# A change to a kernel

A Trainium2 kernel in raw Bass. Each change is traced through the code before it is run; then its result is given, and at the end why.

## The inputs

From the reference program:

~~~python
D_MODEL = 1024
BATCH = 1
SEQ = 512
DEPTH = 2
A_HEADS = 4
A_HEAD_DIM = 64
A_WIDTH = A_HEADS * 2 * A_HEAD_DIM
Q_BLOCK = 128
B_WIDTH = 512
B_GROUPS = 4
B_GROUP_DIM = B_WIDTH // B_GROUPS
B_CHUNK = 128
C_HEADS = 8
C_HEAD_DIM = 64
C_WIDTH = C_HEADS * C_HEAD_DIM
C_PATTERNS = ((128, 1), (512, 4), (2048, 16))
C_BLOCK = 128
N_BRANCH = 3
BRANCH_WIDTH = 512
IN_COLS = 4 * A_WIDTH + 3 * B_WIDTH + 4 * C_WIDTH + N_BRANCH * D_MODEL
ROPE_THETA = 500000.0
ROPE_FRAC = 4
EPS = 1e-6
HEAD_DIM = 64
GROUP_HEADS = 4
GROUP_WIDTH = GROUP_HEADS * HEAD_DIM
N_GROUPS = 4
MIX_WIDTH = N_GROUPS * GROUP_WIDTH
BLOCK = 128
NEG_INF = -1e30
FOX_H = GROUP_HEADS
FOX_BIAS_INIT = 3.0
MLA_H = GROUP_HEADS
MLA_Q_RANK = D_MODEL // 4
MLA_KV_RANK = D_MODEL // 8
MLA_NOPE = HEAD_DIM
MLA_ROPE = HEAD_DIM // 2
MLA_V = HEAD_DIM
ROPE_THETA_2 = 10000.0
SB_H = GROUP_HEADS
SWA_H = GROUP_HEADS
SWA_KV_H = 2
WINDOW = 128
D_FF = ((8 * D_MODEL + 767) // 768) * 256
ALPHA = (2.0 * DEPTH) ** 0.25
def setup_inputs(seed=0):
    out = dict(first_inputs(seed))
    for name, value in second_inputs(seed + 1).items():
        if name != "x":
            out[name + "_2"] = value
    return out
def setup_inputs(seed=0):
    import zlib
    import numpy as np
    out = dict(_drawn_inputs(seed))
    spreads = {}
    factors = {'lam_k1': 2.705,
     'lam_q2': 2.928,
     'subln_g': 3.949,
     'sgu_ln_g': 7.19,
     'sgu_ln_b': 8.0,
     'fox_b_f_2': 64.0,
     'mla_g_q_2': 8.0,
     'mla_g_kv_2': 7.242,
     'swa_sinks_2': 7.216,
     'mix_g_2': 5.257}
    for name, (base, spread) in spreads.items():
        noise = np.random.default_rng([zlib.crc32(name.encode()), seed]).standard_normal(out[name].shape)
        drawn = base * np.exp(spread * noise) if base else spread * noise
        out[name] = __import__('jax').numpy.asarray(drawn.astype(out[name].dtype))
    for name, factor in factors.items():
        out[name] = (out[name] * factor).astype(out[name].dtype)
    return out
~~~

## The kernel

This version passes the check below. Parts that the changes do not touch are left out, as marked.

~~~python
import math
from contextlib import ExitStack
import concourse.bass as bass
from concourse import mybir
F32 = mybir.dt.float32
F32R = mybir.dt.float32r
I32 = mybir.dt.int32
ALU = mybir.AluOpType
ACT = mybir.ActivationFunctionType
AX = mybir.AxisListType
DEPTH = 2
SEQ = 512
D = 1024
P = 128
NB = SEQ // P
KD = D // P
# ... lines 17 to 19 left out
EPS = 1e-6
LN_EPS = 1e-5
ALPHA = (2.0 * DEPTH) ** 0.25
NEG = -(2.0 ** 100)
HD = 64
# ... lines 25 to 31 left out
N_ATT = 8
# ... lines 33 to 38 left out
B2_WO = len(B2_PACKED)
# ... lines 40 to 53 left out
P2_GQ, P2_GKV, P2_MIX, P2_BF, P2_SINK = 0, 2, 3, 11, 12
P2_GIN, P2_BIN, P2_G1, P2_B1 = 16, 24, 32, 40
P2_COLS = 48
COLS = max(P1_COLS, P2_COLS)
# ... lines 58 to 65 left out
    def wait(self, value=None):
        self.eng.wait_ge(self.sem, self.n if value is None else value)
TOTAL1 = {"unit_done": B1_UNITS, "tile_out0": 20 + 3 * KD, "tile_out1": 20 + 3 * KD, "tok_ready": 3 * (NB - 1), "tok_out": 2 * NB,
          "r_ready": 16, "r_out": 16, "rot_loaded0": 64 * N_ATT, "rot_loaded1": 64 * N_ATT, "qk_ready": 2 * N_ATT, "qk_placed": 2 * N_ATT * 32,
          "scores_ready": 64, "max_ready": 64, "probs_ready": 64, "probs_normed": 32, "t_ready": 48, "t_out": 48,
          "pv_done": 32, "o_out": N_ATT, "sq_ready": N_A, "rs_ready": N_A, "z_ready": 4 + N_ATT, "v_ready": NB,
          "vb_ready": 2 * NB, "y_ready": 12, "merged": KD, "stat_ready": 1, "lam_exp": 2}
TOTAL2 = {"unit_done": B2_UNITS, "tile_out0": len(B2_TILES) // 2 + 22, "tile_out1": len(B2_TILES) // 2 + 22,
          "tok_ready": 6 * (NB - 1), "tok_out": 6 * NB, "small_done": 5, "r_ready": 13, "r_out": 13, "rot_loaded0": 128, "rot_loaded1": 128, "qk_ready": 2,
          "scores_ready": 48, "max_ready": 48, "probs_ready": 48, "probs_normed": 24, "t_ready": 48, "t_out": 48,
          "pv_done": 32, "o_out": 8, "sq_ready": 6, "sq_parts": 5, "rs_ready": 6, "y_ready": 8, "sb_scores": 16,
          "sb_ln": 16, "sb_sp": 16, "sb_cum": 16, "sb_sum": 12, "sb_prob": 16, "gate_ln": 1, "gate_ready": 1,
          "latent_ready": 3, "gu_ready": 22}
class Counts:
    def __init__(self, names, stage):
        self.names, self.ones, self.twos = names, min(stage, DEPTH), max(stage - DEPTH, 0)
# ... lines 82 to 84 left out
def program(nc, x_in, pos_in, const_in, mask_in, swa_in, rope2_in, col_in, w_in, row1_in,
            row2_in, out):
    ctx = ExitStack()
    with ctx:
# ... lines 89 to 101 left out
        def sem(name):
            made = ctx.enter_context(nc.semaphore(name))
# ... lines 104 to 111 left out
        act_hi = sb("act_hi", [P, 12, SEQ], F32R)
        act_lo = sb("act_lo", [P, 12, SEQ], F32R)
# ... lines 114 to 123 left out
        colp = sb("colp", [P, COLS])
        small = sb("small", [P, 64])
        ext = [sb(f"ext{i}", [P, SEQ]) for i in range(4)]
# ... lines 127 to 137 left out
        nrm = sb("nrm", [P, SEQ])
        rope_a = sb("rope_a", [P, SEQ])
# ... lines 140 to 145 left out
        hn1 = [sb(f"hn1_{tb}", [P, D], at=addr["act_hi"] + 4 * D * tb) for tb in range(NB)]
# ... lines 147 to 161 left out
        ps = [ctx.enter_context(nc.psum_tensor(f"bank{i}", [P, SEQ], F32)) for i in range(8)]
        PT, S, T, R, O = ps[0:2], ps[2:4], ps[4:6], ps[6], ps[7]
        TOK = ps[2:6]
# ... lines 165 to 171 left out
        sq_tmp = rope_b
        ident = const[:, C_IDENT:C_IDENT + P]
        ones = const[:, C_ONES:C_ONES + P]
# ... lines 175 to 196 left out
        unit_done = sem("unit_done")
# ... lines 198 to 213 left out
        r_ready = sem("r_ready")
        r_out = sem("r_out")
# ... lines 216 to 222 left out
        probs_normed = sem("probs_normed")
        t_ready = sem("t_ready")
        t_out = sem("t_out")
        pv_done = sem("pv_done")
        o_out = sem("o_out")
# ... lines 228 to 232 left out
        y_ready = sem("y_ready")
# ... lines 234 to 244 left out
        sq_parts = sem("sq_parts")
# ... lines 246 to 254 left out
        ENTRY1, ENTRY2, ENTRY_FF = (0, 1), (2, 4), (3, 5)
# ... lines 256 to 280 left out
        def entry_transpose(pe, e, tb, src, halves=(0, 1)):
# ... lines 282 to 294 left out
        def entry_hi(act, e, tb, halves=(0, 1)):
# ... lines 296 to 298 left out
        def entry_lo(dve, e, tb, halves=(0, 1)):
# ... lines 300 to 308 left out
        def rms_scale(dve, e, tb, cols=slice(0, D), ready=norm_in):
            dve.wait_ge(rms_ready, NB * e + tb + 1)
            dst = hn_of(e, tb)[:, cols] if e in ENTRY1 else x[:, tb, cols]
            nc.vector.scalar_tensor_tensor(out=dst, in0=x[:, tb, cols], scalar=small[:, tb:tb + 1], in1=gain_row[:, cols],
                                           op0=ALU.mult, op1=ALU.mult).then_inc(ready, 1)
        def ln_stat(act, st, i, tb):
# ... lines 315 to 317 left out
            st.wait(st(nc.scalar.activation(small[:, 20 + tb:21 + tb], small[:, 16 + tb:17 + tb], ACT.Ln,
                                            scale=1.0 / D, bias=LN_EPS)))
# ... lines 320 to 324 left out
        def ln_scale(dve, i, tb, cols=slice(0, D)):
# ... lines 326 to 328 left out
        def split_wait(pe, n):
            pe.wait_ge(split_done, n + 1)
# ... lines 331 to 334 left out
        def tile_part(pe, n, b, before, ks, kt=KD, mov=None, at=0, done=unit_done):
            m_hi, m_lo = mov if mov else (h_hi, h_lo)
            if 0 in ks:
                split_wait(pe, n)
# ... lines 339 to 347 left out
        def tile_columns(pe, e, n, b, before, part):
            cols = slice(2 * P * part, 2 * P * part + 2 * P)
            if part == 0:
                split_wait(pe, n)
# ... lines 352 to 359 left out
            if part == 1:
                last.then_inc(unit_done, 1)
# ... lines 362 to 367 left out
        def tok_block(n, j, tb, kts, st_hi, st_lo, banks=TOK):
            wh = hi_of(n).rearrange("p (k c) -> p k c", c=SEQ)
            wl = lo_of(n).rearrange("p (k c) -> p k c", c=SEQ)
            cols = slice(tb * P, (tb + 1) * P)
            for k in range(2 * j, min(2 * j + 2, kts)):
                last = mm3(banks[tb][:, :], st_hi[:, k, cols], st_lo[:, k, cols],
                           wh[:, k - 2 * j, :], wl[:, k - 2 * j, :], k == 0, k == kts - 1)
            return last
        def tok_unit(pe, n0, j, units, kts, st_hi, st_lo, before, banks=TOK):
            split_wait(pe, n0 + j)
            for tb in range(NB):
                if j == 0 and before:
                    pe.wait_ge(tok_out, before - NB + tb + 1)
                last = tok_block(n0 + j, j, tb, kts, st_hi, st_lo, banks)
                if j == units - 1 and tb < NB - 1:
                    last.then_inc(tok_ready, 1)
            last.then_inc(unit_done, 1)
# ... lines 385 to 388 left out
        def tok_group_by_block(pe, n0, units, kts, st_hi, st_lo, before, operand, after, banks=TOK):
# ... lines 390 to 393 left out
            split_wait(pe, n0 + units - 1)
            for tb in range(NB):
                for j in range(units - 3, units):
                    last = tok_block(n0 + j, j, tb, kts, st_hi, st_lo, banks)
                    if tb == NB - 1:
                        last.then_inc(unit_done, 1)
# ... lines 400 to 402 left out
        def tok_wait(dve, before, tb, n_end):
            if tb < NB - 1:
                dve.wait_ge(tok_ready, before + tb + 1)
            else:
                dve.wait_ge(unit_done, n_end)
# ... lines 408 to 463 left out
        STEPS = NB * N_ATT
        PARTS, ENDS = {}, {}
        queue = [(name, k) for name in B2_TILES[3:] for k in range(B2_KT.get(name, KD))]
        for step in range(STEPS):
# ... lines 468 to 482 left out
        LATE = {0: "wv", 2: "cq", 4: "ckv", 7: "uv0", 10: "e1", 11: "uv1", 14: "sv0", 18: "e3", 19: "sv1",
                22: "fv0", 26: "e5", 27: "fv1"}
        R2 = {name: i for i, name in enumerate([LATE[step] for step in sorted(LATE)] + ["e7"])}
# ... lines 486 to 491 left out
        assert sum(signal is small_done for signal, _ in DONE.values()) == TOTAL2["small_done"]
        vw_t = ext[3][:, :].rearrange("p (b c) -> p b c", c=P)
        DEST = {"wq0": wq_t[0], "wq1": wq_t[1], "wk": wk_t, "ckv": ckv_t, "cq0": cq_t[0], "cq1": cq_t[1],
# ... lines 495 to 516 left out
        def banks(a, qb):
            if KIND[a] == SB:
                return (S, T)[qb % 2]
            return PT if a == N_ATT - 1 and qb % 2 == 0 else S
        def probs_at(a, qb):
            return sz if KIND[a] == FOX and qb % 2 else prob
        def sb_weights_at(j):
            return pT if j % 2 else (z_t, qr_t)
        def softplus_at(j):
# ... lines 526 to 532 stand in the diff
            return step >= 0 and KIND[step // NB] == SB
        mla_scale = (HD + HD // 2) ** -0.5
        def sync_program(sp):
            def load(n):
                r = TURN[n]
                if r >= RAW:
                    sp.wait_ge(unit_done, RING[r - RAW] + 1)
                sp.dma_start(raw_w[r % RAW][:, :], w_in[n, :, :]).then_inc(raw_loaded[r % RAW], 16)
            def load_extra(e, freed):
                sp.wait_ge(unit_done, freed)
                for i in range(2):
                    n = FIRST_OF[e] + i
                    sp.dma_start(raw_of(n), w_in[n, :, :]).then_inc(extra_loaded[i], 16)
            sp.dma_start(const[:, 0:2 * P], const_in[:, 0:2 * P]).then_inc(ident_loaded, 16)
            sp.dma_start(colp[:, :], col_in[0, :, :]).then_inc(cols_loaded, 16)
# ... lines 548 to 560 left out
            def exchange(dst, src, which, width, half):
                for r in range(0, P, width):
                    for to, of in ((r, r + half), (r + half, r)):
                        sp.dma_start(dst[to:to + half, :], src[of:of + half, :]).then_inc(rot_loaded[which], 16)
# ... lines 565 to 570 left out
            def place1(at, n):
                for f in range(N_ATT):
                    for which, tile in enumerate("qk"):
                        if head_unit(tile, f) == n:
                            sp.wait_ge(qk_ready, at(qk_ready, 2 * f + which + 1))
                            for m in range(2):
                                own, other = slice(HD * m, HD * m + HD), slice(HD * (1 - m), HD * (2 - m))
                                dst = (k_two if which else q_two)[f % 2][m]
                                src = dst if which else q_lo
                                sp.dma_start(dst[other, :].bitcast(F32), src[own, :].bitcast(F32)).then_inc(qk_placed, 16)
# ... lines 581 to 586 left out
            for stage in range(2 * DEPTH):
                layer, n0 = stage % DEPTH, first_unit(stage)
                at = Counts(names, stage)
                for n in range(n0 if stage else RAW, first_unit(stage + 1)):
                    if n not in EXTRA:
                        load(n)
                    if stage < DEPTH:
# ... lines 594 to 599 left out
                        if n == n0 + PARAMS1:
                            sp.dma_start(colp[:, :], col_in[stage + 1, :, :]).then_inc(cols_loaded, 16)
# ... lines 602 to 608 left out
                        continue
                    exchange2(at, n - RAW - n0)
                    if n == n0 + B2_FFN:
                        sp.dma_start(ln_row[:, :], row2_in[layer, 1, :, :]).then_inc(ln_rows_loaded, 16)
# ... lines 613 to 619 stand in the diff
                        sp.dma_start(ln_row[:, :], row2_in[layer, 2, :, :]).then_inc(ln_rows_loaded, 16)
            for tb in range(NB - 1):
                sp.wait_ge(final_ready, tb + 1)
                sp.dma_start(out[tb * P:(tb + 1) * P, :], x[:, tb, :]).then_inc(stored, 16)
# ... lines 624 to 627 left out
        def cast_to(act, n):
            for u in range(cast_units[0], min(n, UNITS - 1) + 1):
                if u in EXTRA:
                    e, i = EXTRA[u]
                    act.wait_ge(extra_loaded[i], 16 * e)
                else:
                    act.wait_ge(raw_loaded[TURN[u] % RAW], 16 * (TURN[u] // RAW + 1))
                nc.scalar.activation(hi_of(u), raw_of(u), ACT.Copy).then_inc(hi_cast, 1)
                cast_units[0] = u + 1
        def split_to(dve, n):
            for u in range(split_units[0], min(n, UNITS - 1) + 1):
                dve.wait_ge(hi_cast, u + 1)
                nc.vector.tensor_tensor(lo_of(u), raw_of(u), hi_of(u).bitcast(F32), ALU.subtract) \
                  .then_inc(split_done, 1)
                split_units[0] = u + 1
        def gain_sums(pe, layer):
            pe.wait_ge(gain_diag_ready, layer + 1)
            diag = gain_diag[layer][:, :, :].rearrange("p k c -> p (k c)")
            for c in range(2):
                nc.tensor.matmul(T[c][:, :], ones, diag[:, SEQ * c:SEQ * (c + 1)], start=True, stop=True).then_inc(gain_summed, 1)
        def gain_copies(act, layer):
            for c in range(2):
                act.wait_ge(gain_summed, 2 * layer + c + 1)
                nc.scalar.activation(gain_row[:, SEQ * c:SEQ * (c + 1)], T[c][:, :], ACT.Copy).then_inc(gain_ready, 1)
# ... lines 652 to 656 left out
        def tensor_block1(pe, layer):
            at, n0, e = Counts(names, layer), layer * B1_UNITS, ENTRY1[layer]
            def v_block(j, tb):
# ... lines 660 to 663 left out
                split_wait(pe, n0 + B1_V + j)
                last = tok_block(n0 + B1_V + j, j, tb, KD, h_hi, h_lo)
                if tb == NB - 1:
                    last.then_inc(unit_done, 1)
# ... lines 668 to 697 left out
            def mix(g):
                pe.wait_ge(vb_ready, at(vb_ready, 2 * NB))
                if g:
                    pe.wait_ge(r_out, at(r_out, g))
# ... lines 702 to 704 left out
                last.then_inc(r_ready, 1)
# ... lines 706 to 714 left out
            def v_transpose(f):
                n = head_unit("v", f)
                pe.wait_ge(tile_out[n % 2], at(tile_out[n % 2], before1(n) + 1))
                pe.wait_ge(r_out, at(r_out, R1["v", f]))
                for b in range(NB):
                    last = nc.tensor.transpose(R[:, b * P:(b + 1) * P], raw_t[0][:, b * P:(b + 1) * P], ident)
                last.then_inc(r_ready, 1)
            def sum_squares(a):
                pe.wait_ge(sq_ready, at(sq_ready, a + 1))
                pe.wait_ge(r_out, at(r_out, R1["sum", a]))
                nc.tensor.matmul(R[:, :], ones, nrm[:, :], start=True, stop=True).then_inc(r_ready, 1)
# ... lines 726 to 741 left out
            def transposes(a, qb):
                pe.wait_ge(probs_normed, at(probs_normed, 4 * a + qb + 1))
# ... lines 744 to 750 left out
            def pv(a, qb):
                if qb == 0:
                    pe.wait_ge(r_out, at(r_out, R1["v", a] + 1))
                    if a:
                        pe.wait_ge(o_out, at(o_out, a))
# ... lines 756 to 767 left out
            def gate_tile(pos, bank, kts, m_hi, m_lo):
                for k in range(kts):
                    j, c = (pos + k) // KD, (pos + k) % KD
                    n = n0 + B1_GATE + j
                    if c == 0:
                        split_wait(pe, n)
# ... lines 774 to 776 left out
                    if c == KD - 1:
                        last.then_inc(unit_done, 1)
# ... lines 779 to 804 left out
            for mm in range(KD):
                if mm == GAIN_TURN and layer + 1 < DEPTH:
                    gain_sums(pe, layer + 1)
                for i in range(3):
# ... lines 809 to 812 left out
                    if mm == 0 and i == 0:
                        pe.wait_ge(y_ready, at(y_ready, 12))
# ... lines 815 to 825 left out
        def scalar_block1(act, st, layer):
# ... lines 827 to 888 left out
            def raw_copy(tile, f):
# ... lines 890 to 897 left out
                nc.scalar.activation(raw_t[tile == "k"][:, :], PT[n % 2][:, :], ACT.Copy,
                                     scale=HD ** -0.5 if tile == "q" else 1.0).then_inc(tile_out[n % 2], 1)
# ... lines 900 to 923 left out
            def softmax_exp(a, qb, m):
                u, nk = 8 * a + 2 * qb + m, (qb + 1) * P
                act.wait_ge(max_ready, at(max_ready, u + 1))
                nc.scalar.activation(prob[m][:, 0:nk], prob[m][:, 0:nk], ACT.Exp, scale=-1.0,
                                     bias=small[:, 24 + 2 * qb + m:25 + 2 * qb + m],
# ... lines 929 to 1010 left out
        def vector_block1(dve, st, layer):
# ... lines 1012 to 1025 left out
            if layer == 0:
# ... lines 1027 to 1042 left out
                st.wait(st(nc.vector.tensor_scalar(rope_b[:, :], rope_a[:, :], -1.0, None, ALU.mult)))
                st.wait(st(nc.vector.tensor_tensor(rope_b[:, :], rope_a[:, :], rope_b[:, :], ALU.max)))
# ... lines 1045 to 1082 left out
            for tb in range(NB):
                st.wait(st(nc.vector.scalar_tensor_tensor(out=ext[tb][:, :], in0=ext[tb][:, :],
# ... lines 1085 to 1088 left out
            def split_y(i):
                st.wait(st(nc.vector.tensor_copy(act_hi[:, i, :], ytmp[:, :])))
                nc.vector.tensor_tensor(act_lo[:, i, :], ytmp[:, :], act_hi[:, i, :].bitcast(F32), ALU.subtract) \
                  .then_inc(y_ready, 1)
            for g in range(4):
# ... lines 1094 to 1097 left out
                dve.wait_ge(r_ready, at(r_ready, g + 1))
                bias = rowp[:, 2 * SEQ + g * P:2 * SEQ + (g + 1) * P].unsqueeze(1).to_broadcast([P, NB, P])
                nc.vector.tensor_tensor(rope_a[:, :].rearrange("p (c t) -> p c t", c=NB),
                                        R[:, :].rearrange("p (c t) -> p c t", c=NB), bias, ALU.add).then_inc(r_out, 1)
                dve.wait_ge(r_out, at(r_out, g + 1))
                dve.wait_ge(tile_out[0], at(tile_out[0], g + 1))
                st.wait(st(nc.vector.scalar_tensor_tensor(out=rope_a[:, :], in0=rope_a[:, :], scalar=0.5, in1=gelu_u[g % 2][:, :],
                                                          op0=ALU.mult, op1=ALU.mult)))
                dve.wait_ge(tile_out[1], at(tile_out[1], g + 1))
                st.wait(st(nc.vector.tensor_tensor(ytmp[:, :], rope_a[:, :], sz[1][:, :], ALU.mult)))
# ... lines 1108 to 1111 left out
            def rotate(tile, f):
# ... lines 1113 to 1121 left out
                st.wait(st(nc.vector.tensor_tensor(rope_a[:, :], rope_a[:, :], rot_t[which][:, :], ALU.add)))
# ... lines 1123 to 1126 left out
                nc.vector.tensor_tensor(lo[:, :], rope_a[:, :], two[0][:, :].bitcast(F32), ALU.subtract).then_inc(qk_ready, 1)
            def row_max(a, qb, m):
                u, nk = 8 * a + 2 * qb + m, (qb + 1) * P
                dve.wait_ge(scores_ready, at(scores_ready, u + 1))
                if u >= 2:
                    dve.wait_ge(probs_normed, at(probs_normed, 4 * a + qb))
                masked_max(banks1(a, qb)[m][:, 0:nk], (causal if a < N_A else mult)[:, SEQ - nk:SEQ], prob[m][:, 0:nk],
                           small[:, 24 + 2 * qb + m:25 + 2 * qb + m]).then_inc(max_ready, 1)
# ... lines 1135 to 1139 left out
            def normalise(a, qb):
                nk = (qb + 1) * P
                l, r = small[:, 32 + 2 * qb:34 + 2 * qb], small[:, 40:42]
                dve.wait_ge(probs_ready, at(probs_ready, 8 * a + 2 * qb + 2))
                st.wait(st(nc.vector.reciprocal(r, l)))
                if a or qb:
                    dve.wait_ge(t_ready, at(t_ready, ti1(a, qb - 1, 1) + 1 if qb else ti1(a - 1, 3, 1) + 1))
                if a < N_A:
                    st.wait(st(nc.vector.tensor_scalar(small[:, 41:42], small[:, 41:42], small[:, 8:9], None, ALU.mult)))
                    st.wait(st(nc.vector.tensor_scalar(prob[1][:, 0:nk], prob[1][:, 0:nk], small[:, 41:42], None, ALU.mult)))
                    nc.vector.scalar_tensor_tensor(out=pn[0][:, 0:nk], in0=prob[0][:, 0:nk], scalar=small[:, 40:41],
                                                   in1=prob[1][:, 0:nk], op0=ALU.mult, op1=ALU.subtract) \
                      .then_inc(probs_normed, 1)
                else:
                    st.wait(st(nc.vector.tensor_scalar(pn[0][:, 0:nk], prob[0][:, 0:nk], small[:, 40:41], None, ALU.mult)))
                    nc.vector.tensor_scalar(pn[1][:, 0:nk], prob[1][:, 0:nk], small[:, 41:42], None, ALU.mult) \
                      .then_inc(probs_normed, 1)
            def epilogue(a, finish=True):
                z = head_unit("z", a)
                dve.wait_ge(tile_out[z % 2], at(tile_out[z % 2], before1(z) + 1))
                if a < N_A:
                    dve.wait_ge(rs_ready, at(rs_ready, a + 1))
                    st.wait(st(nc.vector.tensor_tensor(rope_a[:, :], ext[0][:, :], nrm[:, :], ALU.mult)))
                    st.wait(st(nc.vector.scalar_tensor_tensor(out=ytmp[:, :], in0=rope_a[:, :], scalar=small[:, 9:10],
                                                              in1=sz[a % 2][:, :], op0=ALU.mult, op1=ALU.mult)))
                else:
                    dve.wait_ge(pv_done, at(pv_done, 4 * a + 4))
                    nc.vector.scalar_tensor_tensor(out=ytmp[:, :], in0=O[:, :], scalar=0.5, in1=sz[a % 2][:, :],
                                                   op0=ALU.mult, op1=ALU.mult).then_inc(o_out, 1)
                    dve.wait_ge(o_out, at(o_out, a + 1))
# ... lines 1170 to 1175 left out
            for a in range(N_ATT):
                for qb in range(NB):
# ... lines 1178 to 1192 left out
                    elif qb == 3 and a > N_A:
                        split_y(8 + a - 1 - N_A)
                        dve.wait_ge(y_ready, at(y_ready, 4 + a))
# ... lines 1196 to 1199 left out
            for mm in range(KD):
                if mm == 0 and layer + 1 < DEPTH:
                    gain_diagonal(dve, layer + 1)
                for i in range(3):
                    done = before1(B1_GATE) + 3 * mm + i + 1
                    dve.wait_ge(tile_out[0], at(tile_out[0], done))
                    dve.wait_ge(unit_done, n0 + B1_GATE + gate_units(gate_at(mm, i) + KD, 4))
# ... lines 1207 to 1223 left out
        def tensor_block2(pe, layer):
            at, n0, e, ff = Counts(names, DEPTH + layer), first_unit(DEPTH + layer), ENTRY2[layer], ENTRY_FF[layer]
            def part(name, ks):
                t, (n, pos), kt, mov = TILE[name], WHERE[name], B2_KT.get(name, KD), None
                if kt < KD:
                    pe.wait_ge(latent_ready, at(latent_ready, 3 if kt == 1 else 2))
                    i = 10 if kt == 1 else 8
                    mov = (act_hi[:, i:i + 2, :], act_lo[:, i:i + 2, :])
# ... lines 1232 to 1236 left out
            def r_free(name):
                if R2[name]:
                    pe.wait_ge(r_out, at(r_out, R2[name]))
            def v_transpose(name):
                tile_wait(name)
                r_free(name)
                for b in range(NB):
                    last = nc.tensor.transpose(R[:, b * P:(b + 1) * P], DEST[name][:, b * P:(b + 1) * P], ident)
                last.then_inc(r_ready, 1)
# ... lines 1246 to 1252 stand in the diff
                if KIND[a] == FOX:
                    pe.wait_ge(gate_ready, at(gate_ready, 1))
                elif KIND[a] == MLA:
                    pe.wait_ge(qk_ready, at(qk_ready, 2))
            def bank_wait(a, qb, m):
                if KIND[a] == SB:
# ... lines 1259 to 1263 left out
                    elif w == 2:
# ... lines 1265 to 1267 left out
                elif (a, qb) == (SB0 + 2, 0):
# ... lines 1269 to 1275 left out
            def scores(a, qb):
# ... lines 1277 to 1281 left out
                S = banks(a, qb)
# ... lines 1283 to 1298 left out
            def probs_transpose(a, qb, m):
                u, nk = u_of(a, qb, m), (qb + 1) * P - first_key(a, qb)
                pe.wait_ge(probs_normed, at(probs_normed, u // 2 + 1))
# ... lines 1302 to 1306 left out
            def v_wait(a):
                pe.wait_ge(r_out, at(r_out, R2[v_name(a)] + 1))
                if a:
                    pe.wait_ge(o_out, at(o_out, a))
# ... lines 1311 to 1321 left out
            def sb_scores_of(a, j):
# ... lines 1323 to 1326 left out
                q, k, S = DEST[q_name(a)], DEST[k_name(a)], banks(a, j)
# ... lines 1328 to 1333 left out
            def sb_between(a, j):
                lo, w, S = (NB - 1 - j) * P, w_of(a, j), banks(a, j)
# ... lines 1336 to 1356 left out
            def between(step):
                if is_sb(step):
# ... lines 1359 to 1362 left out
            def weighted_v(step):
                (sb_pv if is_sb(step) else pv)(*divmod(step, NB))
            def fill(step, half):
                for name in dict.fromkeys(name for name, k in PARTS[step, half]):
                    part(name, [k for other, k in PARTS[step, half] if other == name])
            def late_work(name):
                if name == "cq":
                    sum_squares(name, sz[0])
                elif name == "ckv":
                    sum_squares(name, z_t)
                elif name[0] == "e":
# ... lines 1374 to 1379 stand in the diff
            for step in range(STEPS):
                if step < AHEAD_FROM:
                    step_scores(step)
                elif step + 1 < STEPS:
                    step_scores(step + 1)
# ... lines 1385 to 1390 stand in the diff
                if step in LATE:
# ... lines 1392 to 1415 stand in the diff
            tok_group_by_block(pe, n0 + B2_WO + 4, 4, KD, act_hi, act_lo, at(tok_out, NB), (y_ready, at(y_ready, 0)), after_mix,
                               WO_BANKS[1])
            def after_ff(tb):
                if tb and layer + 1 < DEPTH:
                    entry_transpose(pe, ff + 1, tb - 1, x[:, tb - 1, :])
            for hf in range(2):
# ... lines 1422 to 1429 left out
                for c in range(2):
                    g, args = 2 + 2 * hf + c, (tiles // 2, tiles, act_hi, act_lo)
# ... lines 1432 to 1437 left out
        def scalar_block2(act, st, layer):
# ... lines 1439 to 1459 left out
            def tile_copy(name):
# ... lines 1461 to 1464 left out
                elif name == "uv1":
                    act.wait_ge(qk_ready, at(qk_ready, 2))
                scale = 1.0
                if name[1] == "q" and name[0] != "c":
                    scale = mla_scale if name[0] == "u" else HD ** -0.5
                nc.scalar.activation(DEST[name][:, :], PT[t % 2][:, :], ACT.Copy, scale=scale) \
                  .then_inc(tile_out[t % 2], 1)
            def v_copy(name):
                act.wait_ge(r_ready, at(r_ready, R2[name] + 1))
                if name[0] in "sf":
                    a = KIND.index(SB if name[0] == "s" else FOX) + int(name[2])
                    act.wait_ge(pv_done, at(pv_done, NB * (a - 1)))
                dst = vw_t if name == "wv" else vs[int(name[2])][:, :, :]
# ... lines 1478 to 1496 stand in the diff
                if KIND[a] == SWA:
                    sink = colp[:, P2_SINK + head_of(a, m):P2_SINK + head_of(a, m) + 1]
                    st(nc.scalar.activation(small[:, 44 + m:45 + m], sink, ACT.Exp, bias=small[:, 24 + c:25 + c]))
                nc.scalar.activation(probs_at(a, qb)[m][:, 0:nk], probs_at(a, qb)[m][:, 0:nk], ACT.Exp, scale=-1.0, bias=small[:, 24 + c:25 + c],
                                     accum_out=small[:, 32 + c:33 + c]).then_inc(probs_ready, 1)
            def pT_copy(a, qb):
                nk = (qb + 1) * P - first_key(a, qb)
                for m in range(2):
# ... lines 1505 to 1507 left out
                    nc.scalar.activation(pT[m][:, 0:nk], T[m][:, 0:nk], ACT.Copy).then_inc(t_out, 1)
            def sb_softplus(a, j):
                lo, w = (NB - 1 - j) * P, w_of(a, j)
                for m in range(2):
                    el = prob[m][:, lo:SEQ]
                    act.wait_ge(sb_scores, at(sb_scores, w + m + 1))
                    if w == 0:
                        act.wait_ge(probs_normed, at(probs_normed, NB * SB0))
# ... lines 1516 to 1518 left out
                    st.wait(st(nc.scalar.activation(el, el, ACT.Exp, scale=-1.0)))
                    nc.scalar.activation(el, el, ACT.Ln, bias=1.0).then_inc(sb_ln, 1)
# ... lines 1521 to 1527 left out
            def latent_squares(names, squares):
                for name, square in zip(names, squares):
# ... lines 1530 to 1532 left out
                    if name == names[-1]:
                        last.then_inc(sq_ready if len(names) == 1 else sq_parts, 1)
                    else:
                        st.wait(st(last))
            def gate_log():
# ... lines 1538 to 1541 left out
                st.wait(st(nc.scalar.activation(el, el, ACT.Exp, scale=-1.0)))
                nc.scalar.activation(el, el, ACT.Ln, bias=1.0).then_inc(gate_ln, 1)
# ... lines 1544 to 1553 left out
            for step in range(STEPS):
                a, qb = divmod(step, NB)
                ended = ENDS.get((step - 1, 1), [])
# ... lines 1557 to 1573 left out
                if LATE.get(step) == "cq":
                    latent_squares(("cq0", "cq1"), sz)
                elif LATE.get(step) == "ckv":
                    latent_squares(("ckv",), (z_t,))
                tiles_out(ENDS[step, 0])
                if is_sb(step - 1):
                    sb_weights(*divmod(step - 1, NB))
                elif step:
                    pT_copy(*divmod(step - 1, NB))
                if step >= NB + 1 and qb == 1:
                    output_copy(a - 1)
# ... lines 1585 to 1594 stand in the diff
                ln_stat(act, st, LN1[layer], tb)
                if tb < 2:
                    entry_hi(act, ff, tb)
            entry_hi(act, ff, 2)
            entry_hi(act, ff, 3)
            for hf in range(2):
                units, tiles = n0 + B2_PART[hf], FF_PARTS[hf]
                done = len(B2_TILES) // 2 + FF_FIRST[hf]
                cast_to(act, units + 3)
                for j in range(tiles):
                    act.wait_ge(unit_done, units + 2 * j + 1)
                    act.wait_ge(tile_out[1], at(tile_out[1], done + j))
                    nc.scalar.activation(nrm[:, :], PT[0][:, :], ACT.Silu).then_inc(tile_out[0], 1)
                    cast_to(act, units + 2 * j + 4)
# ... lines 1609 to 1622 left out
        def residual_sum(dve, before, n_end, c, scale, tb, sums, banks=TOK):
# ... lines 1624 to 1639 left out
        def vector_block2(dve, st, layer):
# ... lines 1641 to 1657 left out
            def row_max(a, qb, m):
                u, c = u_of(a, qb, m), 2 * qb + m
                nm = small[:, 24 + c:25 + c]
                nk = (qb + 1) * P - first_key(a, qb)
                dve.wait_ge(scores_ready, at(scores_ready, u + 1))
                if u >= 2:
                    dve.wait_ge(probs_normed, at(probs_normed, u // 2 - (KIND[a] == FOX and not is_sb(NB * a + qb - 1))))
                if (a, qb) == (SB0 + 2, 0):
                    dve.wait_ge(sb_sp, at(sb_sp, TOTAL2["sb_sp"]))
                elif (a, qb) == (SB0 + 2, 1):
                    dve.wait_ge(sb_cum, at(sb_cum, TOTAL2["sb_cum"]))
                mask = swa[:, head_of(a, m), 2 * P - nk:2 * P] if KIND[a] == SWA else causal[:, SEQ - nk:SEQ]
                top_ = masked_max(banks(a, qb)[m][:, 0:nk], mask, probs_at(a, qb)[m][:, 0:nk], nm)
                if KIND[a] != SWA:
                    top_.then_inc(max_ready, 1)
                    return
                st.wait(st(top_))
                h = head_of(a, m)
                nc.vector.tensor_tensor(nm, nm, small[:, 48 + h:49 + h], ALU.min).then_inc(max_ready, 1)
            def normalise(a, qb):
# ... lines 1678 to 1683 stand in the diff
                if u:
                    dve.wait_ge(t_ready, at(t_ready, u))
                if (a, qb) == (SB0 + 2, 0):
                    dve.wait_ge(sb_cum, at(sb_cum, TOTAL2["sb_cum"]))
                st.wait(st(nc.vector.tensor_scalar(pn[0][:, 0:nk], probs_at(a, qb)[0][:, 0:nk], small[:, 40:41], None, ALU.mult)))
                nc.vector.tensor_scalar(pn[1][:, 0:nk], probs_at(a, qb)[1][:, 0:nk], small[:, 41:42], None, ALU.mult) \
                  .then_inc(probs_normed, 1)
            def rotate(name, buf, dst):
                dve.wait_ge(rot_loaded[buf], at(rot_loaded[buf], 128))
                rot = rot2[name]
                st(nc.vector.tensor_tensor(rope_a[:, :], raw_t[buf][:, :], cos[:, :], ALU.mult))
                st.wait(st(nc.vector.tensor_tensor(rot[:, :], rot[:, :], sin[:, :], ALU.mult)))
                nc.vector.tensor_tensor(dst[:, :], rope_a[:, :], rot[:, :], ALU.add).then_inc(qk_ready, 1)
            def scaled_split(src, gain, rs, i, ready, count):
                st.wait(st(nc.vector.scalar_tensor_tensor(out=ytmp[:, :], in0=src[:, :], scalar=gain, in1=rs[:, :],
                                                          op0=ALU.mult, op1=ALU.mult)))
                st.wait(st(nc.vector.tensor_copy(act_hi[:, i, :], ytmp[:, :])))
                nc.vector.tensor_tensor(act_lo[:, i, :], ytmp[:, :], act_hi[:, i, :].bitcast(F32), ALU.subtract) \
                  .then_inc(ready, 1)
                dve.wait_ge(ready, at(ready, count))
# ... lines 1704 to 1710 stand in the diff
                dve.wait_ge(signal, at(signal, count))
                nc.vector.tensor_scalar(sz[0][0:4, :], PT[t % 2][0:4, :], colp[0:4, P2_BF:P2_BF + 1], -1.0,
                                        ALU.add, ALU.mult).then_inc(tile_out[t % 2], 1)
            def gate_sums():
# ... lines 1715 to 1746 left out
            def add_squares(name, a, b):
                dve.wait_ge(sq_parts, at(sq_parts, TWO_SQUARES[name]))
                nc.vector.tensor_tensor(a[:, :], a[:, :], b[:, :], ALU.add).then_inc(sq_ready, 1)
            def next_split(name):
                if DONE[name][0] is unit_done:
                    split_to(dve, n0 + WHERE[name][0] + 3)
            for name in FIRST:
                next_split(name)
            for step in range(STEPS):
                a, qb = divmod(step, NB)
                late, made = LATE.get(step, ""), LATE.get(step - 1, "")
                ended = ENDS.get((step - 1, 1), [])
                if "gates" in ended:
                    gate_logits()
                if late[:1] == "e":
# ... lines 1762 to 1772 stand in the diff
                    sb_clear()
                elif is_sb(step):
                    sb_add(*divmod(step - 1, NB))
                if made == "cq":
                    dve.wait_ge(rs_ready, at(rs_ready, SQUARES["cq"]))
                    for i in range(2):
                        scaled_split(cq_t[i], colp[:, P2_GQ + i:P2_GQ + i + 1], sz[0], 8 + i, latent_ready, 1 + i)
                elif made == "ckv":
                    dve.wait_ge(rs_ready, at(rs_ready, SQUARES["ckv"]))
                    scaled_split(ckv_t, colp[:, P2_GKV:P2_GKV + 1], z_t, 10, latent_ready, 3)
                if ROTATE2.get(step - 1) == "kr":
                    rotate("kr", 0, z_t)
                elif ROTATE2.get(step - 1) == "qr":
# ... lines 1786 to 1803 stand in the diff
            split_to(dve, n0 + B2_WO + 5)
            def last_mix(tb):
                residual_sum(dve, at(tok_ready, NB - 1), n0 + B2_WO + 8, 1, ALPHA, tb, True, WO_BANKS[1])
                centre(dve, at(tok_out, NB + tb + 1), tb)
                dve.wait_ge(ln_centre, NB * LN1[layer] + tb + 1)
            for tb in range(NB):
                residual_sum(dve, at(tok_ready, 0), n0 + B2_WO + 4, 0, ALPHA, tb, True, WO_BANKS[0])
            ln_entry(dve, st, ff, LN1[layer], n0 + B2_FFN, last_mix)
            for hf in range(2):
                units, tiles = n0 + B2_PART[hf], FF_PARTS[hf]
                done = len(B2_TILES) // 2 + FF_FIRST[hf]
                dve.wait_ge(unit_done, units)
                for j in range(tiles):
                    dve.wait_ge(tile_out[0], at(tile_out[0], done + j + 1))
                    dve.wait_ge(unit_done, units + 2 * j + 2)
                    nc.vector.tensor_tensor(ytmp[:, :], nrm[:, :], PT[1][:, :], ALU.mult).then_inc(tile_out[1], 1)
                    dve.wait_ge(tile_out[1], at(tile_out[1], done + j + 1))
                    st.wait(st(nc.vector.tensor_copy(act_hi[:, j, :], ytmp[:, :])))
# ... lines 1822 to 1946 left out
    for at, width, half in ((C_ROPE1, HD, HD // 8), (C_ROPE2, 32, 16)):
# ... lines 1948 to 2020 left out
~~~

## The check

Each version is built for the chip and then run in the instruction-level simulator with its race detector on. The run must end, and the outputs must be finite and agree with the reference within bounds. A version can fail by a data race, a semaphore race, a deadlock, NaN or inf, wrong values, a read of memory that it has not written, or a refusal by the build. The simulator fills memory that was never written with NaN and refuses most reads of bytes that still belong to an earlier tile.

## Change 1, to the kernel above

~~~diff
--- before.py
+++ after.py
@@ -526,7 +526,11 @@
             return pn if j % 2 else (rope_a, ext[3])
         def sums_of(a, j):
             return 6 * (a - SB0) + 2 * j
-        WO_BANKS = ((*PT, *S), (*T, *S))
+        WO_BANKS = ((*PT, S[0], R), (*T, S[1], S[0]))
+        TAIL = STEPS - NB - 1
+        assert not any(PARTS[step, half] for step in range(TAIL, STEPS) for half in range(2))
+        OUT_FILL = {TAIL + 2: 0, TAIL + 3: 1}
+        OUT_AT = (ext[0], ext[1], ext[0], ext[1], ext[0], ext[1], ext[3], rope_a)
         def step_before(a, qb, steps=1):
             return divmod(NB * a + qb - steps, NB) if NB * a + qb >= steps else None
         def is_sb(step):
@@ -613,7 +617,7 @@
                         if stage + 1 < 2 * DEPTH:
                             sp.dma_start(colp[:, :], col_in[stage + 1, :, :]).then_inc(cols_loaded, 16)
                     elif n == n0 + B2_WO + 4:
-                        load_extra(ENTRY_FF[layer], n0 + B2_WO + 1)
+                        load_extra(ENTRY_FF[layer], n0 + B2_WO + 2)
                     elif n == first_unit(stage + 1) - 4 and stage + 1 < 2 * DEPTH:
                         load_extra(ENTRY2[layer + 1], n0 + B2_PART[1])
                     elif n == n0 + B2_FFN + 6:
@@ -1246,7 +1250,7 @@
             def sum_squares(name, squares):
                 pe.wait_ge(sq_ready, at(sq_ready, SQUARES[name]))
                 r_free(name)
-                nc.tensor.matmul(R[:, :], ones, squares[:, :], start=True, stop=True).then_inc(r_ready, 1)
+                nc.tensor.matmul((O if name == "e7" else R)[:, :], ones, squares[:, :], start=True, stop=True).then_inc(r_ready, 1)
             def operands_wait(a):
                 tile_wait(q_name(a))
                 tile_wait(k_name(a))
@@ -1374,6 +1378,8 @@
                     sum_squares(name, nrm)
                 else:
                     v_transpose(name)
+            def out_block(j, tb):
+                return tok_block(n0 + B2_WO + j, j, tb, KD, act_hi, act_lo, WO_BANKS[0])
             first_tiles(pe, e, n0, (at(tile_out[0], 0), at(tile_out[1], 0)))
             part(FIRST[2], range(KD))
             AHEAD_FROM = STEPS - NB
@@ -1385,6 +1391,12 @@
                 if step >= 2:
                     weighted_v(step - 2)
                 fill(step, 0)
+                if step in OUT_FILL:
+                    j = OUT_FILL[step]
+                    split_wait(pe, n0 + B2_WO + j)
+                    pe.wait_ge(y_ready, at(y_ready, 4))
+                    pe.wait_ge(r_out, at(r_out, R2["fv1"] + 1))
+                    out_block(j, NB - 1)
                 if step:
                     between(step - 1)
                 fill(step, 1)
@@ -1392,24 +1404,21 @@
                     late_work(LATE[step])
                 if step == AHEAD_FROM - 1:
                     step_scores(step + 1)
-            def out_block(j, tb):
-                return tok_block(n0 + B2_WO + j, j, tb, KD, act_hi, act_lo, WO_BANKS[0])
-            split_wait(pe, n0 + B2_WO)
-            pe.wait_ge(y_ready, at(y_ready, 6))
             pe.wait_ge(max_ready, at(max_ready, u_of(N_ATT - 1, NB - 2, 1) + 1))
             out_block(0, 0)
             weighted_v(STEPS - 2)
             out_block(0, 1)
             between(STEPS - 1)
-            out_block(0, 2)
+            out_block(0, 2).then_inc(unit_done, 1)
+            for tb in range(2):
+                out_block(1, tb)
             weighted_v(STEPS - 1)
-            out_block(0, 3).then_inc(unit_done, 1)
-            for j in range(1, 4):
-                if j == 2:
-                    sum_squares("e7", nrm)
-                elif j == 3:
-                    pe.wait_ge(y_ready, at(y_ready, 8))
-                tok_unit(pe, n0 + B2_WO, j, 4, KD, act_hi, act_lo, 0, WO_BANKS[0])
+            out_block(1, 2).then_inc(unit_done, 1)
+            pe.wait_ge(y_ready, at(y_ready, 6))
+            tok_unit(pe, n0 + B2_WO, 2, 4, KD, act_hi, act_lo, 0, WO_BANKS[0])
+            sum_squares("e7", nrm)
+            pe.wait_ge(y_ready, at(y_ready, 8))
+            tok_unit(pe, n0 + B2_WO, 3, 4, KD, act_hi, act_lo, 0, WO_BANKS[0])
             def after_mix(tb):
                 if tb:
                     entry_transpose(pe, ff, tb - 1, x[:, tb - 1, :])
@@ -1478,19 +1487,21 @@
                 nc.scalar.activation(dst, R[:, :].rearrange("p (b c) -> p b c", c=P), ACT.Copy).then_inc(r_out, 1)
             def rstd(name, dst, width):
                 act.wait_ge(r_ready, at(r_ready, R2[name] + 1))
-                nc.scalar.activation(dst[:, :], R[:, :], ACT.Ln, scale=1.0 / width, bias=EPS).then_inc(r_out, 1)
+                nc.scalar.activation(dst[:, :], (O if name == "e7" else R)[:, :], ACT.Ln, scale=1.0 / width, bias=EPS).then_inc(r_out, 1)
                 act.wait_ge(r_out, at(r_out, R2[name] + 1))
                 nc.scalar.activation(dst[:, :], dst[:, :], ACT.Exp, scale=-0.5).then_inc(rs_ready, 1)
             def output_copy(a):
                 act.wait_ge(pv_done, at(pv_done, 4 * a + 4))
-                if a >= 2:
+                if a in (2, 3, 4, 5):
                     act.wait_ge(y_ready, at(y_ready, 2 * (a // 2)))
-                nc.scalar.activation(ext[a % 2][:, :], O[:, :], ACT.Copy).then_inc(o_out, 1)
+                nc.scalar.activation(OUT_AT[a][:, :], O[:, :], ACT.Copy).then_inc(o_out, 1)
                 if a % 2:
                     act.wait_ge(o_out, at(o_out, a + 1))
-                    st(nc.scalar.activation(nrm[:, :], ext[0][:, :], ACT.Square))
+                    if a == N_ATT - 1:
+                        act.wait_ge(y_ready, at(y_ready, 6))
+                    st(nc.scalar.activation(nrm[:, :], OUT_AT[a - 1][:, :], ACT.Square))
                     st.wait()
-                    nc.scalar.activation(sq_tmp[:, :], ext[1][:, :], ACT.Square).then_inc(sq_parts, 1)
+                    nc.scalar.activation(sq_tmp[:, :], OUT_AT[a][:, :], ACT.Square).then_inc(sq_parts, 1)
             def softmax_exp(a, qb, m):
                 u, nk, c = u_of(a, qb, m), (qb + 1) * P - first_key(a, qb), 2 * qb + m
                 act.wait_ge(max_ready, at(max_ready, u + 1))
@@ -1585,10 +1596,9 @@
                 if "gates" in ended:
                     gate_log()
                 casts_of((*ended, *ENDS[step, 0]))
-                if step == STEPS - NB:
-                    cast_to(act, n0 + B2_WO + 3)
             pT_copy(N_ATT - 1, NB - 1)
             output_copy(N_ATT - 1)
+            cast_to(act, n0 + B2_WO + 3)
             rstd("e7", nrm, 4 * HD)
             cast_to(act, n0 + B2_FFN + 1)
             for tb in range(NB):
@@ -1678,6 +1688,8 @@
                 u, nk = u_of(a, qb, 0), (qb + 1) * P - first_key(a, qb)
                 l, r = small[:, 32 + 2 * qb:34 + 2 * qb], small[:, 40:42]
                 dve.wait_ge(probs_ready, at(probs_ready, u + 2))
+                if NB * a + qb > TAIL:
+                    dve.wait_ge(probs_normed, at(probs_normed, u // 2))
                 if KIND[a] == SWA:
                     st.wait(st(nc.vector.tensor_tensor(l, l, small[:, 44:46], ALU.add)))
                 st.wait(st(nc.vector.reciprocal(r, l)))
@@ -1704,7 +1716,7 @@
             def group_norm(t):
                 if t % 2 == 0:
                     dve.wait_ge(rs_ready, at(rs_ready, SQUARES[f"e{t + 1}"]))
-                scaled_split(ext[t % 2], colp[:, P2_MIX + t:P2_MIX + t + 1], nrm, t, y_ready, t + 1)
+                scaled_split(OUT_AT[t], colp[:, P2_MIX + t:P2_MIX + t + 1], nrm, t, y_ready, t + 1)
             def gate_logits():
                 t = TILE["gates"]
                 signal, count = DONE["gates"]
@@ -1762,11 +1774,13 @@
                     add_squares(late, nrm, sq_tmp)
                 if is_sb(step):
                     sb_softplus_sum(a, qb)
-                else:
+                elif step <= TAIL:
                     row_max(a, qb, 0)
                     row_max(a, qb, 1)
-                for name in ended:
+                for name in (*ENDS.get((step - 1, 0), []), *ended):
                     next_split(name)
+                if made == "cq":
+                    normalise(a, qb)
                 if is_sb(step) and qb == 0:
                     if a > SB0:
                         dve.wait_ge(sb_cum, at(sb_cum, w_of(a, 0)))
@@ -1786,18 +1800,20 @@
                     rotate("qr", 1, qr_t)
                 for tile, steps in ((0, 1), (1, 2)):
                     squared = LATE.get(step - steps, "")
-                    if squared[:1] == "e":
+                    if squared in ("e1", "e3"):
                         group_norm(int(squared[1]) - 1 + tile)
-                if not is_sb(step):
+                if TAIL <= step < STEPS - 1:
+                    row_max(N_ATT - 1, step + 1 - (STEPS - NB), 0)
+                    row_max(N_ATT - 1, step + 1 - (STEPS - NB), 1)
+                if not is_sb(step) and made != "cq":
                     normalise(a, qb)
                 if late == "cq":
                     add_squares("cq", *sz)
                 if "gates" in ENDS.get((step - 2, 1), []):
                     gate_sums()
-                for name in ENDS[step, 0]:
-                    next_split(name)
-                if step == STEPS - NB:
-                    split_to(dve, n0 + B2_WO + 3)
+            group_norm(4)
+            group_norm(5)
+            split_to(dve, n0 + B2_WO + 3)
             add_squares("e7", nrm, sq_tmp)
             group_norm(6)
             group_norm(7)
~~~

### Trace

1. Hunks in order.
 - `WO_BANKS` becomes `(PT0, PT1, S0, R)` and `(T0, T1, S1, S0)`. New names are `TAIL` (32-4-1 = 27), an assert on `PARTS`, `OUT_FILL = {29: 0, 30: 1}` and `OUT_AT`.
 - `load_extra(ENTRY_FF...)` waits for `n0 + B2_WO + 2`.
 - `sum_squares("e7")` writes bank O.
 - `out_block` is defined earlier. PE runs `out_block(0, 3)` in step 29 and `out_block(1, 3)` in step 30, and the tail is reordered.
 - `rstd("e7")` reads O. `output_copy` writes `OUT_AT[a]` and waits for `y_ready` 6 before the last Square.
 - ACT's cast up to WO+3 moves behind the last `output_copy`.
 - `normalise` gains a wait on `probs_normed` after step 27. `group_norm` reads `OUT_AT[t]`.
 - On DVE, `row_max` runs one step ahead from step 27. `next_split` of half 0 moves one step later. `normalise` moves forward at `made == "cq"`. `group_norm(4)`, `group_norm(5)` and the last `split_to` go behind the loop.

2. Numbers. From `LATE`, R2 is wv 0, cq 1, ckv 2, uv0 3, e1 4, uv1 5, sv0 6, e3 7, sv1 8, fv0 9, e5 10, fv1 11, e7 12. The order of the names and `SB0 + 2` suggest SWA 0-1, MLA 2-3, SB 4-5, FOX 6-7. Heads 6 and 7 are steps 24 to 31, and u for (7, 0, 0) is 40.

3. Bank R in the fill. Could tb 3 overwrite a value still wanted? PE waits `r_out, at(r_out, R2["fv1"] + 1)`, which is 12, so the copies of e5 and fv1 are complete. No later printed writer of R exists before the drain, because e7 goes to O. The k 0-1 matmuls of step 29 start the group (`k == 0`), and the k 2-3 matmuls of step 30 add. `between` and `weighted_v` do not name R in what is printed. A `first_mm` clears bits only in its own bank, as the Trainium skill's page "PSUM — Partial Sum Buffer" states, so the interleaved groups in S, T, PT and O do not disturb R.

4. The other banks of group 0. PT0 and PT1 last held scores (7, 2), and `max_ready` up to `u_of(7, 2, 1) + 1` is awaited before `out_block(0, 0)`. S0 held (7, 3). `out_block(0, 2)` follows `between(31)`, whose transposes wait for `probs_normed` of step 31, after `row_max` of that step on DVE. Each bank gets k 0-1, 2-3, 4-5, 6-7 once: tb 0-2 in the tail, tb 3 in steps 29, 30 and then `tok_unit` 2 and 3. `unit_done` still rises once for each of units 0 to 3, by `out_block(0, 2)`, `out_block(1, 2)` and the two `tok_unit` calls. MATMULs complete in program order ("TensorE: Matmul & The Clock Gate" in the Trainium skill), so each increment covers the earlier tb 3 part.

5. Operands. Units 0 and 1 use `act_hi[:, 0:4]`, covered by `y_ready` 4 (e1 at steps 11-12, e3 at 19-20). Unit 2 uses tiles 4-5 behind `y_ready` 6, unit 3 tiles 6-7 behind 8. All are covered.

6. Is the weight of unit WO split in time, now that `split_to(WO+3)` stands behind the loop? PE needs units WO and WO+1 in steps 29 and 30. `next_split` reaches `WHERE[name][0] + 3`, and a tile ending the last packed unit has n = n0+B2_WO-1, so it reaches WO+2. The assert places all parts before step 27, so DVE meets that name at step 27 at the latest. ACT's matching `casts_of` body is left out; its call `casts_of((*ended, *ENDS[step, 0]))` handles the same names. If it casts equally far, no cycle arises. WO+3 needs only the moved cast, and PE needs it after `y_ready` 8.

7. The tail cycle. ACT: `output_copy(7)` waits for `pv_done` 32, copies O to rope_a, waits for `y_ready` 6, squares, then casts. DVE: `group_norm(4)` and `group_norm(5)` need only `rs_ready` of e5, made in the loop; they raise `y_ready` to 6; then `split_to` waits for the casts, then `add_squares`. PE reaches `weighted_v(31)` with units 0 and 1 only. No ring.

8. e7 in O. The last reader of O is `output_copy(7)`. PE waits for `sq_ready`, which follows `sq_parts`, which follows `o_out`. `r_free("e7")` asks for `r_out` 12. `rstd` waits for `r_ready` 13 and reads O. That chain is ordered.

9. `OUT_AT`. Heads 4 and 5 stay in ext[0] and ext[1] until the moved `group_norm`; heads 6 and 7 go to ext[3] and rope_a, so nothing overwrites them. nrm holds e5's rstd until `y_ready` 6, and the new ACT wait precedes the Square into nrm. rope_a and ext[3] served the softplus of SB, which ends with step 23, and vw_t, used by the first heads. Other aliases in lines 495-516 are left out, as is the place of `raw_of` for extra units. The copies are fp32 to fp32 from PSUM by ACT, which is legal.

10. `row_max` ahead. DVE step 27: `row_max` (6, 3), then (7, 0), then `normalise` (6, 3). Scores of step 28 are issued by PE at the end of its step 27 (`step == AHEAD_FROM - 1`), after `between(26)`, which needs nothing of DVE beyond `normalise` of step 26. For (7, 0), `row_max` asks for `probs_normed` 20-1 = 19, meaning step 26 is finished, and it writes `prob`, last used in step 26; step 27 lives in `sz`. At step 29 it serves (7, 2): 22-1 = 21, meaning step 28. The last trip, step 30, serves step 31, whose scores PE issues in step 30. Step 31 has no `row_max`. The columns 24+c and 32+c differ by qb.

11. `small[40:42]` is rewritten by the next `normalise` while the last tensor_scalar may read it. The DRAIN does not make that safe by itself, but the added wait `probs_normed >= u // 2` closes it for steps 28 to 31. For step 27, `row_max` of step 28 already waited for 19.

12. Does PE step 29 block others? The fill needs `r_out` 12, from ACT's copy of fv1, which needs `pv_done` 24. ACT's `pT_copy(28)` needs `between(28)`, after the fill; `v_copy` precedes `pT_copy` unless the left-out lines 1557-1573 differ. `output_copy(6)` needs `pv_done` 28, from `weighted_v(27)` ahead of the fill.

13. `normalise` at step 3 before the cq split: it needs `t_ready` 6, from `between(2)` in PE step 3 after `fill(3, 0)`. A ring needs a latent part in `fill(3, 0)`. The ckv tile, wanted by step 4, plausibly occupies that place, but the schedule lines 468-482 are left out.

14. Group 1 banks. S0 as tb 3 needs the drain of group 0 tb 2. With `before` = 4, `tok_unit`'s formula asks for `tok_out` 4 at tb 3, which covers it, if lines 390-393 call it as the arguments suggest. S1 was last read by `row_max(31)`. R is drained by `residual_sum` for tb 3, before `ln_entry` produces what later transposes read.

15. `load_extra`: unit 0 now finishes before `weighted_v(31)`, unit 1 after it, so +2 keeps the former guarantee. Loads up to WO+3 are issued earlier on the queue, so PE is not starved. The later `colp` reload still follows a unit that waited for `y_ready` 8.

16. Weighing: no fault follows from the printed lines. The riskiest new access is the early accumulation in R, closed by `pe.wait_ge(r_out, at(r_out, R2["fv1"] + 1))`; the nrm reuse is closed by `act.wait_ge(y_ready, at(y_ready, 6))`. Remaining doubt sits in the left-out schedule and aliases. The forecast is a pass.

Verdict before the run: it passes the check (chance of passing: 77 in 100).

### Result

The version passed the check.

## Why change 1 passed

A near version failed with a data race:

~~~text
RaceCondition: Single-core race (core 0)
WRITE(extra_raw2_120) without proper synchronization with prior op READ(vs1_88) which is PE instruction #6186, but this WRITE is only synchronized with PE instructions through #6173. The current op is SDMA packets on HWDGE queue of SP (qSPDynamicHW) engines 0,1,2,3,4,5,6,7,8,9,10,11,12,13,14,15 (#433 on engine 0).
Prior Instruction I-8682 :  PE Matmult wait:S[t_out]>=143 out=[dt.float32@bank7_set+384:[[512, 64], [1, 128]]] in=[dt.float32@pT0_95_set:[[512, 128], [1, 128]], dt.float32@vs1_88_set:[[512, 128], [1, 64]]] start_tensor_calc=True stop_tensor_calc=False tile_size=(128, 64) tile_position=(0, 0) 
[cut]
~~~

From that version to this one:

~~~diff
--- before.py
+++ after.py
@@ -618,5 +618,5 @@
                             sp.dma_start(colp[:, :], col_in[stage + 1, :, :]).then_inc(cols_loaded, 16)
                     elif n == n0 + B2_WO + 4:
-                        load_extra(ENTRY_FF[layer], n0 + B2_WO + 1)
+                        load_extra(ENTRY_FF[layer], n0 + B2_WO + 2)
                     elif n == first_unit(stage + 1) - 4 and stage + 1 < 2 * DEPTH:
                         load_extra(ENTRY2[layer + 1], n0 + B2_PART[1])
~~~

The fragile place is the meaning of `unit_done` at `n0 + B2_WO + 1`. In the kernel before the change, `out_block(0, 3).then_inc(unit_done, 1)` came after `weighted_v(STEPS - 1)`, so that count covered the last read of the FOX value tile. Now `out_block(0, 2).then_inc(unit_done, 1)` comes before `weighted_v(STEPS - 1)`, and `out_block(1, 2).then_inc(unit_done, 1)` is the first increment after it.

The near version differs only in waiting for `+ 1`. Its message names the pair: a DMA on the SP queue writes `extra_raw2_120`, ordered only after PE instructions through #6173, while PE #6186 reads `vs1_88`. That matmul waits `t_out` >= 143. Two first blocks give 2 x 48 = 96, and 143 - 96 = 47 of 48, which is the m = 0 half of step 31. It writes bank7, which is `O`. So the read is in `weighted_v(31)`, and the message shows that the two names share bytes.

The line that keeps the change right is `load_extra(ENTRY_FF[layer], n0 + B2_WO + 2)`. The deciding rule comes from the Trainium skill: matmuls complete in program order, so unit 1's increment also covers the earlier reads of `vs1`. The code supplies the order. The simulator pass does not settle a chip run, which was not run.

The trace in hindsight. The forecast was right. Step 15 decided it: unit 0 ends before `weighted_v(31)` and unit 1 after it, so `+ 2` restores the guarantee. It did not name `vs1` as the memory at stake, and step 16 ranked bank R and `nrm` above this place.

Step 6 rested on the left-out body of `casts_of` and on `WHERE`; step 9 on left-out aliases; step 12 on lines 1557-1573; step 13 on a guess about the ckv tile; step 14 on lines 390-393; the `colp` clause of step 15 on the unprinted `RING` and `RAW`. The run ended without a race, which settles those doubts for the simulator only.

To carry over. When the increment that ends a unit is moved ahead of other PE work, find every wait on that count and ask which reads, beyond the unit's own weights, it used to cover. Here a DMA reusing the value tile's bytes depended on it.
